# A change to a kernel

A Trainium2 kernel in raw Bass. Each change is traced through the code before it is run; then its result is given, and at the end why.

## The inputs

From the reference program:

~~~python
D_MODEL = 1024
BATCH = 1
SEQ = 256
DEPTH = 2
HEAD_DIM = 64
SWA_Q_HEADS = 8
SWA_KV_HEADS = 2
SWA_WINDOW = 128
SB_HEADS = 8
SB_Q_BLOCK = 128
MOBA_HEADS = 8
MOBA_BLOCK = 256
MOBA_TOPK = 3
MOBA_Q_CHUNK = 16
BRANCH_WIDTH = 512
N_BRANCHES = 3
D_FF = 2816
CONV_WIDTH = 3
ROPE_THETA = 10000.0
RMS_EPS = 1e-6
IN_SIZES = (
    SWA_Q_HEADS * HEAD_DIM, SWA_KV_HEADS * HEAD_DIM, SWA_KV_HEADS * HEAD_DIM,
    SB_HEADS * HEAD_DIM, SB_HEADS * HEAD_DIM, SB_HEADS * HEAD_DIM,
    MOBA_HEADS * HEAD_DIM, MOBA_HEADS * HEAD_DIM, MOBA_HEADS * HEAD_DIM,
    N_BRANCHES * D_MODEL,
)
D_IN = sum(IN_SIZES)
CHUNK = 64
Q_BLOCK = 128
ROPE_BASE = 10000.0
LN_EPS = 1e-5
NEG = -1e30
RET_HEADS = 4
RET_DIM = 64
RET_W = RET_HEADS * RET_DIM
MLA_HEADS = 8
MLA_NOPE = 64
MLA_ROPE = 32
MLA_V = 64
MLA_Q_RANK = 256
MLA_KV_RANK = 128
MLA_W = MLA_HEADS * MLA_V
MLSTM_HEADS = 4
MLSTM_DIM = 64
MLSTM_W = MLSTM_HEADS * MLSTM_DIM
MLSTM_CONV = 4
MIX_W = RET_W + MLA_W + MLSTM_W
TOP_K = 2
def setup_inputs(seed=0):
    out = dict(first_inputs(seed))
    for name, value in second_inputs(seed + 1).items():
        if name != "x":
            out[name + "_2"] = value
    return out
def setup_inputs(seed=0):
    import zlib
    import numpy as np
    out = dict(_drawn_inputs(seed))
    spreads = {}
    factors = {'norm_mix': 2.988,
     'sinks': 4.243,
     'conv_b': 4.336,
     'ret_gn_w_2': 27.938,
     'mla_q_norm_w_2': 8.0,
     'mla_kv_norm_w_2': 8.0,
     'mlstm_conv_b_2': 7.128,
     'mlstm_b_i_2': 24.879,
     'mlstm_gn_w_2': 32.802,
     'ln1_w_2': 3.454,
     'ln1_b_2': 3.196,
     'ln2_w_2': 3.613,
     'ln2_b_2': 3.276}
    for name, (base, spread) in spreads.items():
        noise = np.random.default_rng([zlib.crc32(name.encode()), seed]).standard_normal(out[name].shape)
        drawn = base * np.exp(spread * noise) if base else spread * noise
        out[name] = jnp.asarray(drawn.astype(out[name].dtype))
    for name, factor in factors.items():
        out[name] = (out[name] * factor).astype(out[name].dtype)
    return out
~~~

## The kernel

This version passes the check below. Parts that the changes do not touch are left out, as marked.

~~~python
import itertools
from contextlib import ExitStack, contextmanager
import numpy as np
import concourse.bass as bass
from concourse import mybir
F32 = mybir.dt.float32
F32R = mybir.dt.float32r
I32 = mybir.dt.int32
ALU = mybir.AluOpType
ACT = mybir.ActivationFunctionType
AX = mybir.AxisListType
P = 128
S = 256
TT = S // P
D = 1024
KT = D // P
DEPTH = 2
# ... lines 18 to 20 left out
N_EXP = 8
CH = 2048
RAW = 6
AHEAD = 3
NEG = -1e30
# ... lines 26 to 31 stand in the diff
                 "x_turned": 1, "y_free": 1}
FREE_AT_START.update({f"bank_free{i}": 1 for i in range(8)})
class Waits:
# ... lines 35 to 43 left out
    def next(self, sem, n=1):
        return self._count(sem.name, n, FREE_AT_START.get(sem.name, 0))
    def reuse(self, sem):
        return self._count("reuse " + sem.name, 1, 0)
    def all_free(self, sem):
        return self._count("reuse " + sem.name, 0, FREE_AT_START[sem.name])
    def skip(self, sem, n):
        self._count(sem.name, n, 0)
    def product_done(self, behind=0):
# ... lines 53 to 55 left out
        before, turns, chunk, rings = dict(self.passed), dict(self.turns), self.chunk, self.rings
# ... lines 57 to 82 left out
    at, out = 0, {}
# ... lines 84 to 87 left out
SHARED_TABLES = [("ident", P), ("rot64", P), ("cos64", S), ("sin64", S)]
A_TABLES, A_COLS = table_columns(SHARED_TABLES + [
    ("band", S), ("causal", S), ("before01", 3 * P), ("before", 3 * P), ("tri", P), ("ones", P)])
B_TABLES, B_COLS = table_columns(SHARED_TABLES + [
# ... lines 92 to 97 left out
COUNT = 12
UNITS = 12
# ... lines 100 to 102 left out
class Memory:
    def __init__(self, nc, ctx):
        def sb(name, shape, dt=F32):
            return ctx.enter_context(nc.sbuf_tensor(name, shape, dt))
        def sem(name):
            return ctx.enter_context(nc.semaphore(name))
# ... lines 109 to 117 left out
        self.nat = sb("nat", [P, TT, D])
        self.arena = sb("arena", [P, 7680])
# ... lines 120 to 123 left out
        self.small = sb("small", [P, 256])
        self.units = sb("units", [P, COUNT + 1], I32)
        self.places = sb("places", [P, 2 * TT], I32)
        self.token_rows = nc.dram_tensor("token_rows", (UNITS * P, D), F32, kind="Internal").ap()
        self.unit_rows = nc.dram_tensor("unit_rows", (UNITS * P, D), F32, kind="Internal").ap()
        self.zeros = sb("zeros", [P, P], F32R)
        self.bank = [ctx.enter_context(nc.psum_tensor(f"bank{i}", [P, 512], F32))[:] for i in range(8)]
# ... lines 131 to 134 left out
        self.to_act = [sem(f"to_act{i}") for i in range(8)]
        self.to_dve = [sem(f"to_dve{i}") for i in range(8)]
        self.free = [sem(f"bank_free{i}") for i in range(8)]
# ... lines 138 to 144 left out
        self.rows2_loaded = sem("rows2_loaded")
# ... lines 146 to 148 left out
        self.rstd_in = sem("rstd_in")
        self.rstd = sem("rstd")
# ... lines 151 to 184 left out
        self.picks_ready = sem("picks_ready")
        self.x_here = sem("x_here")
        self.result_ready = sem("result_ready")
        self.h_rows = sem("h_rows")
        self.y_rows = sem("y_rows")
        self.blank = sem("blank")
        self.blanked = sem("blanked")
        self.places_ready = sem("places_ready")
        self.scattered = sem("scattered")
        self.x_rows = sem("x_rows")
# ... lines 195 to 200 stand in the diff
        self.logw_ready = sem("logw_ready")
        self.gate_in = sem("gate_in")
        self.gate_out = sem("gate_out")
# ... lines 204 to 212 left out
    def tab(self, tables, name, a=0, b=None):
        lo, hi = tables[name]
        return self.tables[:, lo + a:hi if b is None else lo + b]
class Engine:
    def __init__(self, nc, mem, engine, isa, before=None):
        self.nc, self.m, self.eng, self.isa = nc, mem, engine, isa
        self.w = before.w if before else Waits(engine)
class Tensor(Engine):
    def __init__(self, nc, mem, engine, isa, before=None):
# ... lines 222 to 224 left out
    def bank(self, b):
        if b in self.known:
            self.known.remove(b)
        else:
            self.eng.wait_ge(self.m.free[b], self.w.reuse(self.m.free[b]))
        return self.m.bank[b]
    def chunk(self):
        slot, _, number = self.w.take()
# ... lines 233 to 262 left out
        bank, zeros = self.bank(b), self.m.zeros[:]
# ... lines 264 to 266 left out
    def used(self, last):
        last.then_inc(self.m.w_used, 1)
    def stay_warm(self, n=WARM):
        bank, zeros = self.bank(0), self.m.zeros[:]
        for _ in range(n):
# ... lines 272 to 274 left out
        bank, zeros = self.bank(0), self.m.zeros[:]
        for _ in range(WARM):
# ... lines 277 to 280 left out
        for half in range(2):
# ... lines 282 to 296 left out
        bank = self.bank(b)
# ... lines 298 to 301 left out
    def turn_rows(self, src, banks, ident, tiles=KT):
# ... lines 303 to 312 left out
        bank = self.bank(b)
        last = self.isa.matmul(bank[:, 0:n * S], rot, src, start=True, stop=True)
        last.then_inc(m.to_dve[b], 1)
    def scores(self, b, parts):
        bank = self.bank(b)
        for at, q0, n in ((0, 0, P), (P, P, S)):
# ... lines 319 to 325 left out
        bank = self.bank(b)
# ... lines 327 to 388 left out
class Scalar(Engine):
    def settle(self):
        self.eng.drain()
    def split(self, n=1):
        m = self.m
        for _ in range(n):
            slot, loads, _ = self.w.take()
            self.eng.wait_ge(m.raw_full[slot], loads * 16)
            self.isa.copy(m.w_hi[:, slot, :], m.raw[:, slot, :]).then_inc(m.hi_ready, 1)
    def squares(self, halves=(0, 1)):
        m = self.m
        for half in halves:
# ... lines 401 to 423 left out
    def exp_pair(self, pair, sinks):
        m = self.m
        first = 4 * (pair % 2)
# ... lines 427 to 457 left out
class Vector(Engine):
    def settle(self):
        self.eng.drain()
    def split(self, n=1):
        m = self.m
        for _ in range(n):
            slot, _, number = self.w.take()
            self.eng.wait_ge(m.hi_ready, number + 1)
            self.isa.tensor_tensor(m.w_lo[:, slot, :], m.raw[:, slot, :], m.w_hi[:, slot, :].bitcast(F32),
                                   ALU.subtract).then_inc(m.lo_ready, 1)
    def low_half(self, half, banks, hi, lo, scales=None):
# ... lines 469 to 506 left out
    def maxima(self, h, mask, first, banks=4):
# ... lines 508 to 517 left out
        last.then_inc(m.free[b], 1)
    def subtrahends(self, pair, mask, scale, sink=None, banks=4):
        m = self.m
        self.scale = scale
        first = 4 * (pair % 2)
# ... lines 523 to 533 left out
    def divided(self, pair, sink=None):
        m = self.m
        first = 4 * (pair % 2)
# ... lines 537 to 565 left out
    def oT_low(self, pair, tile0, out=(6, 7)):
# ... lines 567 to 569 left out
        self.isa.tensor_tensor(m.oT_lo[:, tile0 + pair, :], m.bank[b][:, 0:S],
                               m.oT_hi[:, tile0 + pair, :].bitcast(F32), ALU.subtract).then_inc(m.free[b], 1)
class Pool(Engine):
# ... lines 573 to 581 stand in the diff
                self.isa.indirect_dma_start(m.token_rows, bass.IndirectOffsetOnAxis(m.places[:, i:i + 1], 0),
                                            m.x[:, t, :], None).then_inc(m.scattered, 16)
        self.eng.wait_ge(m.scattered, w.next(m.scattered, 16 * 2 * TT))
        with w.repeat(units, POOL_UNIT) as u:
            self.eng.wait_ge(m.x_turned, w.reuse(m.x_turned))
            self.eng.dma_start(x_rows(m), m.token_rows[bass.ds(u * P + P, P)]).then_inc(m.x_rows, 16)
            self.eng.wait_ge(m.y_rows, w.next(m.y_rows))
# ... lines 589 to 598 stand in the diff
        n = a[1] - a[0]
        self.eng.wait_ge(m.rstd_in, self.w.next(m.rstd_in))
        self.isa.tensor_tensor(m.small[:, b:b + n], m.small[:, a[0]:a[1]], m.small[:, HALF:HALF + n], ALU.pow) \
            .then_inc(m.rstd, 1)
# ... lines 603 to 624 left out
class TensorA(Tensor):
    def layer(self, layer):
        m, w = self.m, self.w
        ident, rot = m.tab(A_TABLES, "ident"), m.tab(A_TABLES, "rot64")
# ... lines 629 to 651 left out
        for part, _ in enumerate(self.unit(4, 0)):
            if part == 3:
                self.eng.wait_ge(m.oT_ready, w.next(m.oT_ready))
        for part, _ in enumerate(self.unit(5, 4)):
# ... lines 656 to 661 left out
    def two_by_halves(self, banks, src, turn_banks, ident, roots=None):
# ... lines 663 to 665 left out
        for i, bank in enumerate(banks):
# ... lines 667 to 672 left out
        for i, (bank, c) in enumerate(zip(banks, chunks)):
# ... lines 674 to 679 left out
        for half in range(2):
# ... lines 681 to 705 left out
        last = self.rows([m.bank[4], m.bank[5]], c, D, hid, 2, 0, total, opened=j > 0)
# ... lines 707 to 724 left out
    def inputs(self, job):
        m, hT = self.m, (self.m.hT_hi, self.m.hT_lo)
        kind, _, b = job
# ... lines 728 to 732 left out
        bank, c = self.bank(b), self.chunk()
# ... lines 734 to 740 left out
    def stick_beside_inputs(self, rot):
# ... lines 742 to 758 left out
        def rotation(job):
            _, tile, _ = job
# ... lines 761 to 794 left out
        for half in range(2):
# ... lines 796 to 832 left out
        last = self.rows([m.bank[4], m.bank[5]], c, D, hid, 2, 0, total, opened=True)
# ... lines 834 to 882 left out
    def turned_half(self, half, banks, hi, scales=None):
# ... lines 884 to 886 left out
        for _ in range(n):
# ... lines 888 to 996 left out
def gate_rows(m, t):
    return a_tile(m, GATE_ROWS + 2 * t, 2)
# ... lines 999 to 1006 left out
class VectorA(Vector):
    def layer(self, layer):
# ... lines 1009 to 1021 left out
        first = 1 if layer == 0 else 0
# ... lines 1023 to 1072 left out
        last = self.isa.tensor_copy(m.roots(0), row)
# ... lines 1074 to 1078 left out
    def scaled_out(self, job, behind=0):
        m = self.m
        _, tile, b = job
# ... lines 1082 to 1091 left out
    def stick_beside_inputs(self, tile0, cos, sin):
        m = self.m
        neg = m.tab(A_TABLES, "before")
        def rope(job):
            _, tile, _ = job
# ... lines 1097 to 1161 left out
        at = BIASES[u // 2] * S + 512 * (u % 2)
# ... lines 1163 to 1173 left out
        half = u % 2
# ... lines 1175 to 1184 left out
    def add_half(self, half, products=None):
# ... lines 1186 to 1210 left out
    def hidden(self, p, j, ahead=0):
        m = self.m
        gate = hidden_gate(m).rearrange("p (a b) -> p a b", a=2)
        value = hidden_value(m)
        s = j % 3
        for b, dst, half in ((2 * p, gate, 0), (2 * p + 1, value, 1)):
# ... lines 1217 to 1244 left out
B_MIXER = 17
UNIT = 6 * EXP_STEPS
FIXED = DEPTH * (A_LAYER + B_MIXER) + 3 * FF_SUBS + 1
SHARED = B_TABLES["rot32"][0]
ALPHA = (2 * DEPTH) ** 0.25
LN1, LN2 = 0, 2 * D
QKV_NORM, GN, CONV4, BIAS_I, BIAS_F, B_PARAMS = 0, 3, 7, 27, 28, 29
ST, MV, VAR, RSTD8 = 96, 80, 64, 72
# ... lines 1253 to 1274 left out
class TensorB(TensorA):
    def mixer(self):
        m, w = self.m, self.w
        ident = m.tab(B_TABLES, "ident")
# ... lines 1279 to 1285 left out
        for half in range(2):
            self.used(self.rows(banks, self.chunk(), 384, hT, 4, 4 * half, KT, n=384))
        bank = self.bank(4)
# ... lines 1289 to 1309 left out
        self.used(self.rows([self.bank(1), self.bank(0)], c, D, ckv, 1, 0, 1, col=512))
# ... lines 1311 to 1318 left out
        bank = self.bank(b)
# ... lines 1320 to 1380 left out
    def states(self, ident):
# ... lines 1382 to 1421 left out
        self.used(products(acc[1], chunk, LATENT, False, which=(3,)))
# ... lines 1423 to 1425 left out
        products(acc[1], chunk, OTHERS, True, (0,)).then_inc(m.to_dve[2], 1)
        self.used(products(acc[1], chunk, OTHERS, True, (1,)))
    def key_rows(self, q, k, heads):
        m = self.m
        for h in heads:
# ... lines 1431 to 1433 left out
            self.isa.matmul(bank[:, S:S + P], kh[:, P:S], qh[:, P:S], start=False, stop=True,
                            skip_group_check=True).then_inc(m.to_dve[h], 1)
    def out_rows(self, v_of, n, to):
        m = self.m
        banks = [self.bank(6), self.bank(7)]
        for h in range(4):
# ... lines 1440 to 1443 left out
            first = mm(banks[0][:, at], pt[:, 0:P], v_of(0, h), start=True, stop=True, skip_group_check=True)
            mm(banks[1][:, at], pt[:, P:S], v_of(0, h), start=True, stop=False, skip_group_check=True)
            last = mm(banks[1][:, at], pt[:, S:S + P], v_of(1, h), start=False, stop=True, skip_group_check=True)
        first.then_inc(to[0], 1)
        last.then_inc(to[1], 1)
    def route(self):
        m, w = self.m, self.w
        logits = [self.bank(b)[:, 0:N_EXP] for b in range(TT)]
        self.used(self.rows(logits, self.chunk(), N_EXP, (m.hT_hi, m.hT_lo), KT, 0, KT, n=N_EXP))
        self.eng.wait_ge(m.selected, w.next(m.selected))
        bank = self.bank(2)
        below, ones = m.tab(B_TABLES, "below"), m.tab(B_TABLES, "ones")
# ... lines 1456 to 1460 left out
        mm(bank[:, 16:24], ones, sel[0], start=True, stop=False, skip_group_check=True)
        mm(bank[:, 16:24], ones, sel[1], start=False, stop=True, skip_group_check=True).then_inc(m.placed, 1)
    def experts(self):
# ... lines 1464 to 1486 stand in the diff
        for j, b in enumerate((6, 7)):
            bank = self.bank(b)
            for k in range(4 * j, 4 * j + 4):
                for t in range(TT):
                    last = self.isa.matmul(bank[:, (k % 4) * P:(k % 4 + 1) * P], m.x[:, t, k * P:(k + 1) * P],
                                           picks(m, t), start=t == 0, stop=t == TT - 1, skip_group_check=True)
            last.then_inc(m.to_act[b], 1)
    def turn_unit_rows(self):
# ... lines 1495 to 1497 left out
        for k in range(KT):
            last = self.isa.transpose(banks[k // 4][:, (k % 4) * P:(k % 4 + 1) * P], x_rows(m)[:, k * P:(k + 1) * P],
                                      m.tab(B_TABLES, "ident"))
            if k == 3:
                last.then_inc(m.to_act[6], 1)
        last.then_inc(m.to_act[7], 1)
    def rows_up(self, b):
        m = self.m
        bank = self.bank(b)
        for half in range(2):
            self.used(self.rows([bank], self.chunk(), 512, (m.hT_hi, m.hT_lo), 4, 4 * half, KT))
    def turn_hidden(self):
        m = self.m
        self.eng.wait_ge(m.h_rows, self.w.next(m.h_rows))
        bank = self.bank(2)
        for k in range(4):
# ... lines 1514 to 1520 stand in the diff
        if step == 0:
            for b in (4, 5):
                self.bank(b)
        for c in range(2):
            if between and c:
                between()
            chunk = self.chunk()
            hid = tuple(a[:, at + 2 * c:at + 2 * c + 2, 0:P] for a in (m.oT_hi, m.oT_lo))
            for half in range(2):
                last = self.rows([m.bank[4 + half]], chunk, D, hid, 2, 0, 2 if step == EXP_STEPS - 1 and c else 3,
# ... lines 1531 to 1543 stand in the diff
    return m.probs[:, :, :].rearrange("p a b -> p (a b)")[:, 0:D]
def route_part(m, i, n=16):
    return m.arena[:, ROUTE + 16 * i:ROUTE + 16 * i + n]
def chosen(m, t):
    return route_part(m, 0)[:, 8 * t:8 * t + 8]
class ScalarB(ScalarA):
    def mixer(self, layer):
# ... lines 1551 to 1557 left out
        for t in range(TT):
# ... lines 1559 to 1564 left out
            self.eng.drain().then_inc(m.free[6 + t], 1)
# ... lines 1566 to 1584 left out
        self.isa.activation(l, l, ACT.Exp, scale=-1.0)
        self.settle()
        self.isa.activation(l, l, ACT.Ln, bias=1.0).then_inc(m.l_ready, 1)
# ... lines 1588 to 1635 left out
        for t in range(TT):
            self.eng.wait_ge(m.to_act[6 + t], w.next(m.to_act[6 + t]))
# ... lines 1638 to 1646 left out
        for t in range(TT):
            self.isa.activation(m.nat[:, t, 768:D], m.bank[4 + t][:, S:2 * S], ACT.Sigmoid).then_inc(m.free[4 + t], 1)
# ... lines 1649 to 1652 left out
    def conv_rows_out(self, b, i):
        m = self.m
        self.eng.wait_ge(m.w_used, self.w.product_done())
        self.isa.activation(conv_rows(m, i), m.bank[b], ACT.Copy).then_inc(m.free[b], 1)
        self.eng.drain().then_inc(m.conv_raw, 1)
    def decays(self, h):
        m = self.m
        bank, e = M_BANKS[h], decays(m, h)
        self.eng.wait_ge(m.to_act[bank], self.w.next(m.to_act[bank]))
# ... lines 1662 to 1664 left out
        last.then_inc(m.free[bank], 1)
# ... lines 1666 to 1674 left out
    def hidden(self, p, ahead=0):
# ... lines 1676 to 1680 left out
        self.eng.drain().then_inc(m.free[2 * p], 1)
        self.split(1 + ahead)
        self.eng.wait_ge(m.hid, self.w.next(m.hid))
        self.isa.copy(m.oT_hi[:, 2 * p:2 * p + 2, :], hidden_value(m)).then_inc(m.hid_hi, 1)
    def experts(self):
        m, w = self.m, self.w
        self.high_turned((0, 1, 2, 3), m.hT_hi)
        self.split(1)
        self.eng.wait_ge(m.d_ready, w.next(m.d_ready))
        d = route_part(m, 10, 2)
# ... lines 1691 to 1712 stand in the diff
            self.split(4)
            self.eng.wait_ge(m.w_used, self.w.product_done(1))
            self.eng.wait_ge(m.y_free, self.w.reuse(m.y_free))
            for half in range(2):
# ... lines 1717 to 1722 stand in the diff
        self.eng.wait_ge(m.w_used, self.w.product_done())
        self.isa.activation(g_rows(m), m.bank[0], ACT.Silu).then_inc(m.silu_done, 1)
        self.eng.drain().then_inc(m.free[0], 1)
    def hidden_turned(self, at=0):
        m = self.m
        self.eng.wait_ge(m.to_act[2], self.w.next(m.to_act[2]))
        self.isa.copy(m.oT_hi[:, at:at + 4, 0:P], by_head(m.bank[2])).then_inc(m.hid_hi, 1)
    def gathered(self):
        m = self.m
        for j, b in enumerate((6, 7)):
            self.eng.wait_ge(m.to_act[b], self.w.next(m.to_act[b]))
            self.isa.copy(m.hT_hi[:, 4 * j:4 * j + 4, 0:P], by_head(m.bank[b])).then_inc(m.act_hi, 1)
def decays(m, h):
    return m.arena[:, B_EXP + (h % 2) * 512:B_EXP + (h % 2) * 512 + 384]
class VectorB(VectorA):
    def normed_start(self):
# ... lines 1739 to 1747 left out
        self.eng.wait_ge(m.rstd, self.w.next(m.rstd))
# ... lines 1749 to 1752 left out
    def mixer(self, layer):
# ... lines 1754 to 1764 left out
        self.eng.drain().then_inc(m.rstd_in, 1)
        self.split(1)
        self.eng.wait_ge(m.rstd, w.next(m.rstd))
# ... lines 1768 to 1774 left out
        for i, at, bias in ((2, GATE_I, BIAS_I), (0, GATE_F, BIAS_F)):
            last = self.isa.tensor_scalar(gate_row(m, i), m.bank[4][at:at + 4, 0:S], par[at:at + 4, bias:bias + 1], None,
                                          ALU.add)
        last.then_inc(m.free[4], 1)
# ... lines 1779 to 1904 left out
    def head_stats(self, rows):
# ... lines 1906 to 1912 left out
        mv = m.small[:, MV:MV + 16].rearrange("p (i two) -> p i two", two=2)
        self.isa.tensor_scalar(m.small[:, VAR:VAR + 8], mv[:, :, 1], 1e-5, None, ALU.add).then_inc(m.rstd_in, 1)
    def head_norm(self, rows_of, col):
        m = self.m
        self.eng.wait_ge(m.rstd, self.w.next(m.rstd))
# ... lines 1918 to 1924 left out
    def scaled_half(self, half, banks, tokens=range(TT)):
        m = self.m
        c = slice(512 * half, 512 * half + 512)
        for t in tokens:
            b = banks[t]
            self.isa.scalar_tensor_tensor(m.x[:, t, c], m.x[:, t, c], ALPHA, m.bank[b], ALU.mult, ALU.add) \
                .then_inc(m.free[b], 1)
# ... lines 1932 to 1935 left out
    def normed_by_tokens(self, at, loaded, banks):
        m, w = self.m, self.w
        halves = (slice(0, 512), slice(512, D))
        def centered(t, c):
            self.isa.scalar_tensor_tensor(m.x[:, t, c], m.x[:, t, c], m.small[:, MV + 2 * t:MV + 2 * t + 1],
                                          m.arena[:, at + c.start:at + c.stop], ALU.subtract, ALU.mult)
        def finished(t, c):
            return self.isa.scalar_tensor_tensor(m.x[:, t, c], m.x[:, t, c], m.small[:, RSTD8 + t:RSTD8 + t + 1],
                                                 m.arena[:, at + D + c.start:at + D + c.stop], ALU.mult, ALU.add)
        for t in range(TT):
            if t == 0:
                self.eng.wait_ge(m.to_dve[banks[0]], w.next(m.to_dve[banks[0]]))
# ... lines 1948 to 1953 left out
            self.isa.tensor_scalar(m.small[:, VAR + t:VAR + t + 1], m.small[:, MV + 2 * t + 1:MV + 2 * t + 2], 1e-5, None,
                                   ALU.add).then_inc(m.rstd_in, 1)
            if t == 0:
                self.eng.wait_ge(loaded, w.next(loaded, 16))
                for c in halves:
                    centered(t, c)
        self.eng.wait_ge(m.rstd, w.next(m.rstd))
        finished(0, halves[0])
        centered(1, halves[0])
        self.settle()
        self.eng.wait_ge(m.rstd, w.next(m.rstd))
        finished(1, halves[0]).then_inc(m.nat_ready, 1)
        centered(1, halves[1])
# ... lines 1967 to 1994 stand in the diff
        self.hidden(0)
        with w.repeat((FF_SUBS - 1) // 2, DVE_SWIGLU_TURN):
# ... lines 1997 to 1999 left out
        self.eng.wait_ge(m.to_dve[4], w.next(m.to_dve[4]))
        self.scaled_half(0, (4, 5))
        self.normed_by_tokens(LN2, m.rows2_loaded, (6, 7))
    def hidden(self, p, ahead=0):
# ... lines 2004 to 2012 left out
        self.isa.tensor_tensor(m.oT_lo[:, 2 * p:2 * p + 2, :], hidden_value(m), m.oT_hi[:, 2 * p:2 * p + 2, :].bitcast(F32),
                               ALU.subtract).then_inc(m.hid_ready, 1)
        self.eng.drain().then_inc(m.free[2 * p + 1], 1)
    def route(self):
# ... lines 2017 to 2021 left out
        tt, ts = self.isa.tensor_tensor, self.isa.tensor_scalar
        sel, lg, gate, place = (route_part(m, i) for i in (0, 1, 2, 3))
        best, second, tmp = (route_part(m, i) for i in (4, 5, 6))
# ... lines 2025 to 2027 left out
        after, better, greater = (a.rearrange("p (t e j) -> p t e j", t=TT, e=8) for a in eights)
        for t in range(TT):
            self.isa.tensor_copy(lg[:, 8 * t:8 * t + 8], m.bank[t][:, 0:8]).then_inc(m.free[t], 1)
        slots = m.tab(B_TABLES, "slots")
        def by_tile(a):
            return a.rearrange("p (t e) -> p t e", t=TT)
        shape = [P, TT, 8, 8]
        mine, other = (by_tile(lg).unsqueeze(a).to_broadcast(shape) for a in (3, 2))
# ... lines 2036 to 2059 left out
        tt(d, vals[:, 2:4], vals[:, 0:2], ALU.subtract).then_inc(m.d_ready, 1)
        self.eng.wait_ge(m.placed, w.next(m.placed))
        self.isa.scalar_tensor_tensor(place, m.bank[2][:, 0:16], 1.0, sel, ALU.add, ALU.mult)
        self.isa.tensor_copy(counts, m.bank[2][:, 16:24]).then_inc(m.free[2], 1)
        self.settle()
        ts(place, place, -1.0, None, ALU.add)
        self.settle()
# ... lines 2067 to 2093 stand in the diff
        tt, ts = self.isa.tensor_tensor, self.isa.tensor_scalar
        place, best, second, beyond = (route_part(m, i) for i in (3, 4, 5, 6))
        d, s, rank = route_part(m, 10, 2), route_part(m, 11, 4), route_part(m, 14, 8)
        slots = m.tab(B_TABLES, "slots")
        eights = m.arena[:, ROUTE + 256:ROUTE + 384]
        start, further, rows = eights[:, 0:8], eights[:, 8:16], eights[:, 16:32]
# ... lines 2100 to 2110 stand in the diff
        self.settle()
        tt(rows, rows, beyond, ALU.add)
        self.settle()
        tt(chosen_rows[:, 0:16], best, rows, ALU.mult)
        tt(chosen_rows[:, 16:32], second, rows, ALU.mult)
# ... lines 2116 to 2120 left out
        self.eng.wait_ge(m.e_ready, w.next(m.e_ready))
        ts(s[:, 0:2], d, 1.0, None, ALU.add)
        self.settle()
# ... lines 2124 to 2129 stand in the diff
            self.eng.wait_ge(m.act_hi, self.w.next(m.act_hi))
            self.isa.tensor_tensor(m.hT_lo[:, 4 * j:4 * j + 4, 0:P], by_head(m.bank[b]),
                                   m.hT_hi[:, 4 * j:4 * j + 4, 0:P].bitcast(F32), ALU.subtract).then_inc(m.free[b], 1)
        self.eng.drain().then_inc(m.x_here, 1)
    def hidden_rows(self):
        m = self.m
        self.settle()
        self.eng.wait_ge(m.silu_done, self.w.next(m.silu_done))
        self.eng.wait_ge(m.w_used, self.w.product_done())
        self.isa.tensor_tensor(h_rows(m), g_rows(m), m.bank[1], ALU.mult).then_inc(m.h_rows, 1)
        self.eng.drain().then_inc(m.free[1], 1)
    def hidden_turned(self, at=0):
        m = self.m
        self.eng.wait_ge(m.hid_hi, self.w.next(m.hid_hi))
        self.isa.tensor_tensor(m.oT_lo[:, at:at + 4, 0:P], by_head(m.bank[2]), m.oT_hi[:, at:at + 4, 0:P].bitcast(F32),
                               ALU.subtract).then_inc(m.hid_ready, 1)
        self.eng.drain().then_inc(m.free[2], 1)
# ... lines 2147 to 2186 stand in the diff
ACT_SWIGLU_TURN = {"hid": 2, "chunks": 6}
DVE_SWIGLU_TURN = {"silu_done": 2, "hid_hi": 2, "chunks": 6}
PE_UNIT = {
    "reuse bank_free0": 7, "reuse bank_free1": 7, "reuse bank_free2": 7,
    "reuse bank_free4": 1, "reuse bank_free5": 1, "reuse bank_free6": 1, "reuse bank_free7": 1,
    "hid_ready": 7, "x_rows": 16, "x_here": 1, "h_rows": 7, "chunks": 42}
ACT_UNIT = {"to_act2": 7, "to_act6": 1, "to_act7": 1, "reuse h_rows": 7, "reuse y_free": 1, "chunks": 42}
DVE_UNIT = {"act_hi": 2, "silu_done": 7, "hid_hi": 7, "chunks": 42}
POOL_UNIT = {"reuse x_turned": 1, "y_rows": 1, "y_stored": 16}
def program(nc, inp, out):
    with ExitStack() as ctx:
# ... lines 2198 to 2200 left out
        def _(sp):
            w = Waits(sp)
            w.rings = 0
            sp.dma_start(m.x[:], inp["x"][0].rearrange("(t p) d -> p t d", p=P)).then_inc(m.x_loaded, 16)
            def load(chunk):
# ... lines 2206 to 2212 stand in the diff
            before = (DEPTH * A_LAYER + B_MIXER) // RAW + 1
            load(0)
            sp.dma_start(m.tables[:, 0:SHARED], inp["tables_a"][:, 0:SHARED]).then_inc(m.shared_loaded, 16)
            sp.dma_start(m.all_cols[:], inp["cols_a"]).then_inc(m.cols_loaded, 16)
            for j in range(1, RAW):
                load(j)
            with w.repeat(before - 1, {"chunks": RAW}) as i:
                for j in range(RAW):
                    load(i * RAW + (RAW + j))
            sp.wait_ge(m.blank, w.next(m.blank))
            for c in range(before * RAW, FIXED + RAW):
                load(c)
                if blanks:
# ... lines 2226 to 2237 stand in the diff
            sp.wait_ge(m.stored, w.next(m.stored, 16 * TT))
        @block.gpsimd
        def _(pool):
# ... lines 2241 to 2244 left out
            for sem in [m.hi_ready, m.lo_ready, m.w_used, m.probs_turned, m.weighed, m.h_rows, m.x_turned, m.y_free] + m.free:
# ... lines 2246 to 2264 left out
            for layer in range(DEPTH):
                e.power((CMS, CMS + 4), CRS)
                e.power((VAR, VAR + 8), RSTD8)
                e.power((VAR, VAR + 8), RSTD8)
                for at, loaded in ((LN1, m.rows_loaded), (LN2, m.rows2_loaded)):
                    pool.dma_start(m.arena[:, at:at + 2 * D], inp["norms"][layer, at:at + 2 * D].partition_broadcast(P)) \
                        .then_inc(loaded, 16)
                for t in range(TT):
                    e.power((VAR + t, VAR + t + 1), RSTD8 + t)
                if layer == 0:
                    for t in range(TT):
# ... lines 2276 to 2282 stand in the diff
            a.split(1)
            act.wait_ge(m.cols_loaded, 16)
            for layer in range(DEPTH):
# ... lines 2286 to 2293 left out
        def _(dve):
# ... lines 2295 to 2310 left out
        def _(pe):
# ... lines 2312 to 2340 left out
    before = i[:, None] < i[None, :]
# ... lines 2342 to 2344 left out
        ident=np.eye(P), rot64=rotation(DH // 2), cos64=cos, sin64=sin,
        band=np.concatenate([window, causal], 1), causal=np.concatenate([0 * one, causal], 1),
        before01=np.concatenate([before, one, before], 1),
        before=np.concatenate([np.where(before, 0.0, NEG), 0 * one, np.where(before, 0.0, NEG)], 1),
# ... lines 2349 to 2375 left out
    for half in range(2):
# ... lines 2377 to 2398 left out
    before = i[:, None] < i[None, :]
# ... lines 2400 to 2416 left out
    def add(w, k):
        out.extend(chunk_of(w[a:a + k]) for a in range(0, w.shape[0], k))
# ... lines 2419 to 2445 left out
        for half in range(2):
# ... lines 2447 to 2495 left out
~~~

## The check

Each version is built for the chip and then run in the instruction-level simulator with its race detector on. The run must end, and the outputs must be finite and agree with the reference within bounds. A version can fail by a data race, a semaphore race, a deadlock, NaN or inf, wrong values, a read of memory that it has not written, or a refusal by the build. The simulator fills memory that was never written with NaN and refuses most reads of bytes that still belong to an earlier tile. The race detector takes semaphore waits and drains, with what follows from them, as order. Queue order serves between TensorE's matmuls and transposes, except in the row-tile case below; on another engine it does not order a compute instruction's write after an earlier compute instruction's read, whatever the distance. It also counts as data races, when nothing orders them, two engines on one PSUM bank and 32-partition quadrant, reads included; two matmuls from different row tiles of one tiling mode into one bank and quadrant; and two Pool instructions in which different Q7 cores both read or both write the same 16 partitions, the cores being counted from each operand's start partition. A wait on an engine's compute instruction covers its earlier compute instructions. Most reads of SBUF or PSUM bytes last written under another tensor's name are refused, padding included.

## Change 1, to the kernel above

~~~diff
--- before.py
+++ after.py
@@ -26,6 +26,7 @@
 SCALE = DH**-0.5
 FF_SUBS = D_FF // 256
 EXP_STEPS = D_EXP // 512
+LAST_EXPERT = N_EXP - 1
 A_LAYER = 15 + 18 + 6 + 3 * FF_SUBS
 assert A_LAYER % RAW == 0
 FREE_AT_START = {"hi_ready": RAW, "lo_ready": RAW, "w_used": RAW, "probs_turned": 4, "weighed": 2, "h_rows": 1,
@@ -195,6 +196,9 @@
         self.x_turned = sem("x_turned")
         self.y_stored = sem("y_stored")
         self.y_free = sem("y_free")
+        self.y_last = sem("y_last")
+        self.picks_turned = sem("picks_turned")
+        self.shares_used = sem("shares_used")
         self.shares = [sem(f"shares{t}") for t in range(TT)]
         self.n_ready = sem("n_ready")
         self.lom_ready = sem("lom_ready")
@@ -573,9 +577,9 @@
     def experts(self):
         m, w = self.m, self.w
         self.eng.wait_ge(m.units_ready, w.next(m.units_ready))
-        units = self.isa.value_load(m.units[0:1, COUNT:COUNT + 1], min_val=8, max_val=11)
+        units = self.isa.value_load(m.units[0:1, COUNT:COUNT + 1], min_val=7, max_val=10)
         self.eng.wait_ge(m.places_ready, w.next(m.places_ready))
-        self.eng.wait_ge(m.blanked, w.next(m.blanked, 16 * (UNITS - 1 + UNITS - N_EXP)))
+        self.eng.wait_ge(m.blanked, w.next(m.blanked, 16 * (UNITS - 1 + UNITS - LAST_EXPERT)))
         for which in range(2):
             for t in range(TT):
                 i = 2 * which + t
@@ -589,10 +593,13 @@
             self.eng.dma_start(m.unit_rows[bass.ds(u * P, P)], y_rows(m)).then_inc(m.y_stored, 16)
             self.eng.wait_ge(m.y_stored, w.next(m.y_stored, 16))
             self.eng.sem_inc(m.y_free, 1)
+        self.eng.wait_ge(m.picks_turned, w.next(m.picks_turned))
         for t in range(TT):
+            if t:
+                self.eng.wait_ge(m.shares_used, w.next(m.shares_used))
             for which in range(2):
                 i = 2 * which + t
-                self.isa.indirect_dma_start(share(m, which, t), None, m.unit_rows,
+                self.isa.indirect_dma_start(share(m, which), None, m.unit_rows,
                                             bass.IndirectOffsetOnAxis(m.places[:, i:i + 1], 0)).then_inc(m.shares[t], 16)
     def power(self, a, b):
         m = self.m
@@ -1464,23 +1471,47 @@
         m, w = self.m, self.w
         self.gather()
         self.eng.wait_ge(m.units_ready, w.next(m.units_ready))
-        units = self.isa.value_load(m.units[0:1, COUNT:COUNT + 1], min_val=8, max_val=11)
+        units = self.isa.value_load(m.units[0:1, COUNT:COUNT + 1], min_val=7, max_val=10)
         self.eng.wait_ge(m.x_here, w.next(m.x_here))
         with w.repeat(units, PE_UNIT):
-            self.rows_up(0)
-            self.rows_up(1)
-            for step in range(EXP_STEPS - 2):
-                self.rows_up(0)
-                self.turn_hidden()
-                self.rows_up(1)
-                self.rows_down(step)
-            self.rows_up(0)
-            self.turn_hidden()
-            self.rows_up(1)
+            self.unit_steps()
             self.turn_unit_rows()
             self.rows_down(EXP_STEPS - 2, self.turn_hidden, m.x_turned)
             self.rows_down(EXP_STEPS - 1)
             self.eng.wait_ge(m.x_here, w.next(m.x_here))
+        self.unit_steps(self.turn_picks)
+        self.rows_down(EXP_STEPS - 2, self.turn_hidden)
+        self.rows_down(EXP_STEPS - 1, ends=(m.to_act[4], m.to_act[5]))
+        self.rows_to_tokens()
+    def unit_steps(self, first=lambda: None):
+        self.rows_up(0)
+        self.rows_up(1)
+        first()
+        for step in range(EXP_STEPS - 2):
+            self.rows_up(0)
+            self.turn_hidden()
+            self.rows_up(1)
+            self.rows_down(step)
+        self.rows_up(0)
+        self.turn_hidden()
+        self.rows_up(1)
+    def turn_picks(self):
+        m = self.m
+        self.eng.wait_ge(m.picks_ready, self.w.next(m.picks_ready))
+        bank = self.bank(3)
+        for t in range(TT):
+            last = self.isa.transpose(bank[:, t * P:(t + 1) * P], picks(m, t), m.tab(B_TABLES, "ident"))
+        last.then_inc(m.to_act[3], 1)
+    def rows_to_tokens(self):
+        m = self.m
+        self.eng.wait_ge(m.picks_turned, self.w.next(m.picks_turned))
+        for t in range(TT):
+            for half in range(2):
+                if t == 0:
+                    self.eng.wait_ge(m.y_last, self.w.next(m.y_last))
+                b = TOKEN_BANKS[2 * t + half]
+                self.isa.matmul(self.bank(b), turned_picks(m, t), y_rows(m)[:, 512 * half:512 * half + 512],
+                                start=True, stop=True).then_inc(m.to_dve[b], 1)
     def gather(self):
         m = self.m
         self.eng.wait_ge(m.picks_ready, self.w.next(m.picks_ready))
@@ -1514,7 +1545,7 @@
             last = self.isa.transpose(bank[:, k * P:(k + 1) * P], h_rows(m)[:, k * P:(k + 1) * P],
                                       m.tab(B_TABLES, "ident"))
         last.then_inc(m.to_act[2], 1)
-    def rows_down(self, step, between=None, behind=None):
+    def rows_down(self, step, between=None, behind=None, ends=None):
         m = self.m
         at = LAST_HIDDEN if step == EXP_STEPS - 1 else 0
         self.eng.wait_ge(m.hid_ready, self.w.next(m.hid_ready))
@@ -1531,13 +1562,17 @@
                                  col=512 * half, opened=step > 0 or c > 0)
                 if behind is not None and c == half == 0:
                     last.then_inc(behind, 1)
-            self.used(last)
+                if ends is not None and c:
+                    last.then_inc(ends[half], 1)
+            if ends is None or c == 0:
+                self.used(last)
 def arena_part(at, n):
     return lambda m, t=0: m.arena[:, at + t * n:at + (t + 1) * n]
-picks = arena_part(0, P)
+picks, turned_picks = arena_part(0, P), arena_part(2 * P, P)
 g_rows, h_rows = arena_part(768, 512), arena_part(1280, 512)
 ROUTE = 4 * D + 48
 LAST_HIDDEN = 4
+TOKEN_BANKS = (0, 1, 3, 6)
 def x_rows(m):
     return m.nat[:, 0, :]
 def y_rows(m):
@@ -1691,22 +1726,11 @@
         self.isa.activation(d, d, ACT.Exp).then_inc(m.e_ready, 1)
         self.gathered()
         self.eng.wait_ge(m.units_ready, w.next(m.units_ready))
-        units = self.isa.value_load(m.units[0:1, COUNT:COUNT + 1], min_val=8, max_val=11)
+        units = self.isa.value_load(m.units[0:1, COUNT:COUNT + 1], min_val=7, max_val=10)
         self.eng.preload_act_table(ACT.Silu)
         self.split(1)
         with w.repeat(units, ACT_UNIT):
-            self.split(1)
-            self.gate_rows()
-            self.split(2)
-            for _ in range(EXP_STEPS - 2):
-                self.split(2)
-                self.gate_rows()
-                self.hidden_turned()
-                self.split(4)
-            self.split(2)
-            self.gate_rows()
-            self.hidden_turned()
-            self.split(2)
+            self.unit_steps()
             self.gathered()
             self.split(1)
             self.hidden_turned(LAST_HIDDEN)
@@ -1717,6 +1741,33 @@
                 self.isa.copy(y_rows(m)[:, 512 * half:512 * half + 512], m.bank[4 + half]) \
                     .then_inc(m.free[4 + half], 1)
             self.eng.drain().then_inc(m.y_rows, 1)
+        self.unit_steps(self.picks_out)
+        self.split(1)
+        self.hidden_turned(LAST_HIDDEN)
+        self.split(1)
+        self.eng.wait_ge(m.y_free, self.w.reuse(m.y_free))
+        for half in range(2):
+            self.eng.wait_ge(m.to_act[4 + half], self.w.next(m.to_act[4 + half]))
+            self.isa.copy(y_rows(m)[:, 512 * half:512 * half + 512], m.bank[4 + half]).then_inc(m.y_last, 1)
+    def unit_steps(self, first=lambda: None):
+        self.split(1)
+        self.gate_rows()
+        self.split(2)
+        first()
+        for _ in range(EXP_STEPS - 2):
+            self.split(2)
+            self.gate_rows()
+            self.hidden_turned()
+            self.split(4)
+        self.split(2)
+        self.gate_rows()
+        self.hidden_turned()
+        self.split(2)
+    def picks_out(self):
+        m = self.m
+        self.eng.wait_ge(m.to_act[3], self.w.next(m.to_act[3]))
+        self.isa.copy(m.arena[:, 2 * P:4 * P], m.bank[3][:, 0:2 * P]).then_inc(m.free[3], 1)
+        self.eng.drain().then_inc(m.picks_turned, 1)
     def gate_rows(self):
         m = self.m
         self.eng.wait_ge(m.h_rows, self.w.reuse(m.h_rows))
@@ -1967,28 +2018,6 @@
         finished(0, halves[1])
         self.settle()
         finished(1, halves[1]).then_inc(m.nat_ready, 1)
-    def row_stats(self, half):
-        m = self.m
-        for t in range(TT):
-            i = ST + 12 * t + 6 * half
-            self.isa.bn_stats(m.small[:, i:i + 6], m.x[:, t, 512 * half:512 * half + 512])
-    def layer_norm(self, at, ready):
-        m = self.m
-        self.settle()
-        for t in range(TT):
-            self.isa.bn_aggr(m.small[:, MV + 2 * t:MV + 2 * t + 2], m.small[:, ST + 12 * t:ST + 12 * t + 12])
-        self.settle()
-        mv = m.small[:, MV:MV + 4].rearrange("p (i two) -> p i two", two=2)
-        self.isa.tensor_scalar(m.small[:, VAR:VAR + 2], mv[:, :, 1], 1e-5, None, ALU.add).then_inc(m.rstd_in, 1)
-        self.eng.wait_ge(m.rstd, self.w.next(m.rstd))
-        self.eng.wait_ge(m.rows2_loaded, self.w.next(m.rows2_loaded, 16))
-        for t in range(TT):
-            x = m.x[:, t, :]
-            self.isa.scalar_tensor_tensor(x, x, m.small[:, MV + 2 * t:MV + 2 * t + 1], m.arena[:, at:at + D],
-                                          ALU.subtract, ALU.mult)
-            self.settle()
-            self.isa.scalar_tensor_tensor(x, x, m.small[:, RSTD8 + t:RSTD8 + t + 1], m.arena[:, at + D:at + 2 * D],
-                                          ALU.mult, ALU.add).then_inc(ready, 1)
     def feed_forward(self):
         m, w = self.m, self.w
         self.low_turned((0, 1, 2, 3), m.hT_hi, m.hT_lo)
@@ -2067,27 +2096,28 @@
         for t in range(TT):
             self.isa.tensor_scalar(picks(m, t), slots, place[:, 8 * t:8 * t + 1], None, ALU.is_equal)
         self.eng.drain().then_inc(m.picks_ready, 1)
-        full, rank = (route_part(m, i, 8) for i in (13, 14))
+        full, rank, from_last = (route_part(m, i, 8) for i in (13, 14, 15))
         ts(full, counts, float(P), None, ALU.is_gt)
-        self.isa.tensor_copy(m.units[:, 0:8], slots[:, 0:8])
-        self.isa.tensor_scalar(m.units[:, 11:12], slots[:, 0:1], 0.0, None, ALU.mult)
+        self.isa.tensor_copy(m.units[:, 0:LAST_EXPERT], slots[:, 0:LAST_EXPERT])
+        self.isa.tensor_scalar(m.units[:, 10:12], slots[:, 0:2], 0.0, float(LAST_EXPERT), ALU.mult, ALU.add)
         self.settle()
         one = m.tab(B_TABLES, "ones")[:, 0:8]
         self.isa.tensor_tensor_scan(rank, one, full, 0.0, ALU.mult, ALU.add)
         self.settle()
-        ts(m.units[:, COUNT:COUNT + 1], rank[:, 7:8], 8.0, None, ALU.add)
+        ts(m.units[:, COUNT:COUNT + 1], rank[:, 7:8], float(LAST_EXPERT), None, ALU.add)
+        ts(from_last, slots[:, 0:8], -float(LAST_EXPERT), None, ALU.add)
         shape = [P, 3, 8]
         mine = eights[1][:, 0:24].rearrange("p (k e) -> p k e", k=3)
         tt(mine, rank.unsqueeze(1).to_broadcast(shape), slots[:, 1:4].unsqueeze(2).to_broadcast(shape), ALU.is_equal)
         self.settle()
         tt(mine, mine, full.unsqueeze(1).to_broadcast(shape), ALU.mult)
         self.settle()
-        tt(mine, mine, slots[:, 0:8].unsqueeze(1).to_broadcast(shape), ALU.mult)
+        tt(mine, mine, from_last.unsqueeze(1).to_broadcast(shape), ALU.mult)
         self.settle()
         rests = eights[2][:, 0:3]
         self.isa.tensor_reduce(rests, mine, AX.X, ALU.add)
         self.settle()
-        self.isa.tensor_copy(m.units[:, 8:11], rests)
+        ts(m.units[:, LAST_EXPERT:LAST_EXPERT + 3], rests, float(LAST_EXPERT), None, ALU.add)
         self.eng.drain().then_inc(m.units_ready, 1)
     def rows_of_tokens(self):
         m, w = self.m, self.w
@@ -2100,11 +2130,12 @@
         chosen_rows, at = eights[:, 32:64], eights[:, 64:68]
         def by_tile(a):
             return a.rearrange("p (t e) -> p t e", t=TT)
-        self.isa.scalar_tensor_tensor(further, rank, 6.0, slots[:, 0:8], ALU.add, ALU.subtract)
-        ts(start, slots[:, 0:8], float(P), None, ALU.mult)
+        ts(start[:, 0:LAST_EXPERT], slots[:, 0:LAST_EXPERT], float(P), None, ALU.mult)
+        ts(start[:, LAST_EXPERT:8], rank[:, 7:8], float(LAST_EXPERT), float(P), ALU.add, ALU.mult)
+        ts(further, rank, LAST_EXPERT - 2.0, float(P), ALU.add, ALU.mult)
         ts(beyond, place, P - 0.5, None, ALU.is_gt)
         self.settle()
-        ts(further, further, float(P), None, ALU.mult)
+        tt(further, further, start, ALU.subtract)
         tt(by_tile(rows), by_tile(place), start.unsqueeze(1).to_broadcast([P, TT, 8]), ALU.add)
         self.settle()
         tt(by_tile(beyond), by_tile(beyond), further.unsqueeze(1).to_broadcast([P, TT, 8]), ALU.mult)
@@ -2124,6 +2155,12 @@
         self.isa.reciprocal(s[:, 0:2], s[:, 0:2])
         self.settle()
         tt(s[:, 2:4], s[:, 0:2], d, ALU.mult)
+        self.settle()
+        share7 = route_part(m, 9, 4)
+        tt(share7[:, 0:2], s[:, 0:2], by_tile(best)[:, :, LAST_EXPERT], ALU.mult)
+        tt(share7[:, 2:4], s[:, 2:4], by_tile(second)[:, :, LAST_EXPERT], ALU.mult)
+        self.settle()
+        tt(share7[:, 0:2], share7[:, 0:2], share7[:, 2:4], ALU.add)
     def gathered(self):
         m = self.m
         for j, b in enumerate((6, 7)):
@@ -2147,40 +2184,92 @@
     def experts(self):
         m, w = self.m, self.w
         self.eng.wait_ge(m.units_ready, w.next(m.units_ready))
-        units = self.isa.value_load(m.units[0:1, COUNT:COUNT + 1], min_val=8, max_val=11)
+        units = self.isa.value_load(m.units[0:1, COUNT:COUNT + 1], min_val=7, max_val=10)
         self.gathered()
         self.rows_of_tokens()
         with w.repeat(units, DVE_UNIT):
+            self.unit_steps()
+            self.gathered()
+            self.hidden_turned(LAST_HIDDEN)
             self.split(4)
-            self.hidden_rows()
-            for _ in range(EXP_STEPS - 2):
-                self.split(2)
-                self.hidden_turned()
-                self.split(2)
-                self.hidden_rows()
-                self.split(2)
+        place = route_part(m, 3)
+        for t in range(TT):
+            e = 8 * t + LAST_EXPERT
+            self.isa.tensor_scalar(picks(m, t), m.tab(B_TABLES, "slots"), place[:, e:e + 1], None, ALU.is_equal)
+        self.eng.drain().then_inc(m.picks_ready, 1)
+        self.unit_steps(self.scaled_rows, self.shares_in(0, 0), self.shares_in(0, 1), lambda: None,
+                        self.shares_in(1, 0), self.shares_in(1, 1))
+        self.hidden_turned(LAST_HIDDEN)
+        self.split(1)
+        self.result()
+    def unit_steps(self, *beside):
+        self.split(4)
+        self.hidden_rows()
+        for step in range(EXP_STEPS - 2):
             self.split(2)
             self.hidden_turned()
             self.split(2)
             self.hidden_rows()
-            self.gathered()
-            self.hidden_turned(LAST_HIDDEN)
-            self.split(4)
+            if beside:
+                beside[step]()
+            self.split(2)
+        self.split(2)
+        self.hidden_turned()
+        self.split(2)
+        self.hidden_rows()
+        if beside:
+            beside[EXP_STEPS - 2]()
+    def scaled_rows(self):
+        m = self.m
         for t in range(TT):
             self.isa.tensor_scalar(m.x[:, t, :], m.x[:, t, :], ALPHA, None, ALU.mult)
-        for t in range(TT):
+    def shares_in(self, t, which):
+        m = self.m
+        gate = route_part(m, 11, 4)[:, 2 * which + t:2 * which + t + 1]
+        def add():
             self.settle()
-            self.eng.wait_ge(m.shares[t], w.next(m.shares[t], 32))
-            for which in range(2):
-                i = 2 * which + t
-                gate = route_part(m, 11, 4)[:, i:i + 1]
-                self.isa.scalar_tensor_tensor(m.x[:, t, :], share(m, which, t), gate, m.x[:, t, :], ALU.mult, ALU.add)
-                self.settle()
-        for half in range(2):
-            self.row_stats(half)
-        self.layer_norm(LN2, m.result_ready)
-def share(m, which, t):
-    return m.nat[:, t, :] if which == 0 else m.arena[:, t * D:(t + 1) * D]
+            if which == 0:
+                self.eng.wait_ge(m.shares[t], self.w.next(m.shares[t], 32))
+            last = self.isa.scalar_tensor_tensor(m.x[:, t, :], share(m, which), gate, m.x[:, t, :], ALU.mult, ALU.add)
+            if which:
+                last.then_inc(m.shares_used, 1)
+        return add
+    def result(self):
+        m, w = self.m, self.w
+        share7 = route_part(m, 9, 4)
+        def var_of(t):
+            for half in range(2):
+                b = TOKEN_BANKS[2 * t + half]
+                x = m.x[:, t, 512 * half:512 * half + 512]
+                self.eng.wait_ge(m.to_dve[b], w.next(m.to_dve[b]))
+                self.isa.scalar_tensor_tensor(x, m.bank[b], share7[:, t:t + 1], x, ALU.mult, ALU.add)
+            self.settle()
+            for half in range(2):
+                i = ST + 12 * t + 6 * half
+                self.isa.bn_stats(m.small[:, i:i + 6], m.x[:, t, 512 * half:512 * half + 512])
+            self.settle()
+            self.isa.bn_aggr(m.small[:, MV + 2 * t:MV + 2 * t + 2], m.small[:, ST + 12 * t:ST + 12 * t + 12])
+            self.settle()
+            self.isa.tensor_scalar(m.small[:, VAR + t:VAR + t + 1], m.small[:, MV + 2 * t + 1:MV + 2 * t + 2], 1e-5, None,
+                                   ALU.add).then_inc(m.rstd_in, 1)
+        def centered(t):
+            self.isa.scalar_tensor_tensor(m.x[:, t, :], m.x[:, t, :], m.small[:, MV + 2 * t:MV + 2 * t + 1],
+                                          m.arena[:, LN2:LN2 + D], ALU.subtract, ALU.mult)
+        def finished(t):
+            self.settle()
+            self.eng.wait_ge(m.rstd, w.next(m.rstd))
+            self.isa.scalar_tensor_tensor(m.x[:, t, :], m.x[:, t, :], m.small[:, RSTD8 + t:RSTD8 + t + 1],
+                                          m.arena[:, LN2 + D:LN2 + 2 * D], ALU.mult, ALU.add).then_inc(m.result_ready, 1)
+        self.settle()
+        self.eng.wait_ge(m.rows2_loaded, w.next(m.rows2_loaded, 16))
+        var_of(0)
+        centered(0)
+        var_of(1)
+        finished(0)
+        centered(1)
+        finished(1)
+def share(m, which):
+    return m.nat[:, which, :]
 PE_FFN_TURN = {
     "reuse bank_free0": 1, "reuse bank_free1": 1, "reuse bank_free2": 1, "reuse bank_free3": 1,
     "hid_ready": 2, "chunks": 6}
@@ -2206,7 +2295,7 @@
                 raw, _, number = w.take()
                 sp.wait_ge(m.w_used, number + 1)
                 sp.dma_start(m.raw[:, raw, :], inp["weights"][chunk]).then_inc(m.raw_full[raw], 16)
-            blanks = [(m.token_rows, u) for u in range(1, UNITS)] + [(m.unit_rows, u) for u in range(N_EXP, UNITS)]
+            blanks = [(m.token_rows, u) for u in range(1, UNITS)] + [(m.unit_rows, u) for u in range(LAST_EXPERT, UNITS)]
             def blank(rows, unit):
                 sp.dma_start(rows[unit * P:(unit + 1) * P].rearrange("p (n c) -> p n c", n=4),
                              m.all_cols[:, BLANK].unsqueeze(1).to_broadcast([P, 4, D // 4])).then_inc(m.blanked, 16)
@@ -2226,12 +2315,14 @@
                     blank(*blanks.pop(0))
             assert not blanks
             sp.wait_ge(m.units_ready, w.next(m.units_ready))
-            units = sp.value_load(m.units[0:1, COUNT:COUNT + 1], min_val=8, max_val=11)
+            units = sp.value_load(m.units[0:1, COUNT:COUNT + 1], min_val=7, max_val=10)
             with w.repeat(units, {"chunks": UNIT}) as u:
                 for at, first, end in ((0, RAW, UNIT), (1, 0, RAW)):
                     expert = sp.value_load(m.units[0:1, bass.ds(u + at, 1)], min_val=0, max_val=N_EXP - 1)
                     for j in range(first, end):
                         load(expert * UNIT + (FIXED + j))
+            for j in range(RAW, UNIT):
+                load(LAST_EXPERT * UNIT + FIXED + j)
             for t in range(TT):
                 sp.wait_ge(m.result_ready, w.next(m.result_ready))
                 sp.dma_start(out[0, t * P:(t + 1) * P], m.x[:, t, :]).then_inc(m.stored, 16)
@@ -2276,7 +2367,8 @@
                         e.power((VAR + t, VAR + t + 1), RSTD8 + t)
                 else:
                     e.experts()
-                    e.power((VAR, VAR + 2), RSTD8)
+                    for t in range(TT):
+                        e.power((VAR + t, VAR + t + 1), RSTD8 + t)
         @block.scalar
         def _(act):
             a = ScalarA(nc, m, act, nc.scalar)
~~~

### Trace

1. Hunks in order.
 - `LAST_EXPERT` = 7; semaphores `y_last`, `picks_turned`, `shares_used`.
 - Pool: unit bounds 7..10, one more blank, gathers gated by `picks_turned` and `shares_used`, `share` loses `t`.
 - PE: `unit_steps`, a static last unit, `turn_picks` (bank 3), `rows_to_tokens` (banks 0, 1, 3, 6), `ends` in `rows_down`; `turned_picks` at arena 256:512.
 - ACT: last unit, `picks_out`, `y_last`.
 - DVE: `row_stats` and `layer_norm` removed; `units` and row numbers changed; `share7` in route part 9; second `picks`; new `result`.
 - SP: blanks from unit 7, a static tail of loads; Pool: `power` per tile.

2. The unit table. Columns 0:7 hold 0..6, 7:10 hold `rests` + 7, 10:12 hold 7, and column 12 holds the full count + 7. With two picks for each of 256 tokens, 512 assignments allow at most three experts above 128 (3·129 = 387, 4·129 = 516), so the count is 7..10. With no full expert `rests` is 0 and column 7 reads 7. With expert 3 full, `from_last` is −4 and column 7 reads 3, while column 8 reads 7. SP reads `u + 1` ≤ 10, so the entry after the last looped unit is always 7. The prefetch of six chunks is then expert 7's, and `for j in range(RAW, UNIT)` loads its other 36. The table closes.

3. Row numbers. For e < 7 `start` is 128e, and for e = 7 it is 128·(count of full experts + 7), the block after the looped units. A token beyond 128 gets place + start + (rank+5)·128 − start, which equals (7 + rank − 1)·128 + (place − 128), the rest unit. The highest block is 10 of 12. `further` and `start` are written before a `settle` and subtracted after it. Nothing is off here.

4. Does expert 7 count twice? Its first-128 tokens gather from `unit_rows` block `units`, which no `y_rows` store reaches. Blanks cover blocks 7..11 and Pool waits for 16·(11+5) on `blanked`, so that gather returns the blank value. Their contribution then comes through `share7`. A token of expert 7 beyond 128 has no 1 in `picks`, since `slots` is compared with place, so the product gives 0 and the gather gives the rest unit. Sixteen blanks fit in the 218 − 162 = 56 fixed loads.

5. Input rows of the last unit. Pool at u = units − 1 loads block `units`; PE's last loop trip runs `turn_unit_rows` on it and waits `x_here`. The static unit starts with expert 7's rows in `hT`, and unused rows are blank rather than unwritten.

6. Chunk counts. EXP_STEPS is 42/6 = 7. PE in the last unit takes 28 up + 14 down = 42. ACT `unit_steps` splits 1 + 2 + 5·6 + 4 = 37, then 1 + 1, giving 39. DVE splits 4 + 5·6 + 4 = 38, then 1, also 39. Both therefore need to enter three ahead, which is the value of `AHEAD`. ACT shows two `split(1)` calls in `experts`; the earlier splits and the body of `product_done` are left out. Can a three-chunk lead fit the waits? DVE's last `hidden_rows` could require up to chunk 39, which is the first half of `rows_down(5)`, before `between`; PE reaches it without that `h_rows`. The printed counts agree with each other.

7. The missing `used` on the final chunk. `if ends is None or c == 0` skips one `w_used`. SP loads nothing afterwards, and the end of ACT waits on `to_act[4]` and `to_act[5]` instead of `product_done(1)`. Each is raised by that half's last matmul at c = 1. ACT reads bank 4 while PE may write bank 5, different banks.

8. The picks. DVE rewrites arena 0:256 after its first `gathered`, which waited `act_hi` after the PE gathers, so the old readers are done. The drain raises `picks_ready` to its second value. PE transposes into bank 3, ACT copies to arena 256:512, and the drain raises `picks_turned`. `g_rows` starts at 768 and LN2 at 2048, so neither overlaps. The operands are F32 with `ident`, as in `turn_unit_rows`.

9. `nat` as share buffer. nat[:, 0] is `x_rows`, last read by PE's transposes in the last loop trip. Pool gathers only after `picks_turned`, which follows later PE transposes through ACT. For t = 1 the same two rows are overwritten after `shares_used`; that comes from the second add of t = 0, and a wait on it covers the first add. Storage of the last `y_rows` was waited in the loop.

10. Is there a cycle? DVE's step 1 waits `shares[0]`, Pool waits `picks_turned`, ACT waits bank 3, and PE waits `picks_ready`, raised before DVE entered the unit. Pool's t = 1 gather needs DVE step 2, and DVE needs t = 1 only at step 4. `beside` has six entries for indices 0..5. No cycle forms.

11. `m.x`. `scaled_rows` writes x; the scatter DMAs that read x were waited by Pool before the first `x_rows` load, which leads through PE and ACT to DVE's `act_hi`. Each add begins with `settle`, and `result` opens with one.

12. Last products. ACT waits `y_free` for the previous store before writing `y_rows`, then raises `y_last` per half. PE waits 1, then 2; t = 1 is covered. Banks 0, 1, 3, 6 were freed by `gate_rows`, `hidden_rows`, `picks_out` and `gathered`. The dtype of `probs` is left out.

13. `result`. Each add has one PSUM operand, which the Trainium skill's PSUM page allows for VectorE. Adds, `bn_stats`, `bn_aggr` and the variance are each separated by `settle`. `centered(0)` writes x after those drains, and `finished` drains first. Pool issues two `power` calls on separate columns, and the two `rstd` waits take them in order. `rows2_loaded` is waited once, and arena 2048:4096 is no longer near any share. `share7` is computed after `settle` from `s`, `best` and `second`. Hidden users of part 9 cannot be seen, but the printed operands stay intact.

14. Waits after a runtime loop. Code after `w.repeat(units, ...)` now waits on loop semaphores such as `h_rows`, so values must contain units times the per-unit count. The body of `repeat` is left out. Per-unit dictionaries still match: seven of banks 0, 1 and 2, and 42 chunks.

15. Weighing: no printed line gives a fault. The riskiest new access is the overwrite of `nat` by the t = 1 gathers, closed by `self.eng.wait_ge(m.shares_used, w.next(m.shares_used))`. The remaining doubt is the lead of three chunks and the unseen `repeat`. The forecast is a pass.

Verdict before the run: it passes the check (chance of passing: 72 in 100).

### Result

The version deadlocked.

~~~text
DeadlockException: Deadlock detected!
simulate(): machine quiescent with 10 timeline(s) still parked — deadlock:
  The program has branches, so an instruction said to be still to come may never run.
  Core 0: ACT is stuck at I-2976 (TensorCopy, kernel.py:401): raw_full2 (Sem102) is 1456 and must be >= 1472. Everything found on this core that adds to it has run; SP I-855 (DMACopy, kernel.py:2297) is the last in program order.
  Core 0: PE is stuck at I-16340 (RegisterAlu, just before kernel.py:1513): y_last (Sem193) is 0 and must be >= 1. ACT I-2981 (TensorCopy, kernel.py:1751) would add 1, but comes 3 instructions after I-2976, where ACT is stuck; 1 more instruction would add to it.
  Core 0: PL is stuck at I-1064 (TensorTensor, kernel.py:608): rstd_in (Sem144) is 17 and must be >= 18. DVE I-6502 (TensorScalarPtr, kernel.py:2253) would add 1, but comes 8 instructions after I-6493, where DVE is stuck; 1 more instruction would add to it.
  Core 0: DVE is stuck at I-6493 (TensorScalarPtr, kernel.py:2245): to_dve0 (Sem117) is 34 and must be >= 35. PE I-16342 (Matmult, kernel.py:1513) would add 1, but comes 1 instruction after I-16340, where PE is stuck.
  Core 0: SP
~~~

## Trying a fix

ACT waits at a `split` copy for `raw_full2` >= 1472, 92 loads of slot 2; SP made 91. `FIXED` is 212, so seven looped units plus the static one give 212 + 8·42 = 548 chunks. ACT asks for a 549th. Step 6 gave ACT a lead of three. In `experts`, `split(1)` then `gate_rows` must cover the two chunks of `rows_up(0)`; if the left-out `product_done` subtracts `AHEAD`, which is likely, lead + 1 − 3 = 2, so the lead is four. DVE's `split(4)` before `hidden_rows` gives three. The static unit therefore needs 38 ACT splits and 39 DVE splits; change 1 wrote 37 + 1 + 1 for ACT. Before `y_last`, the surplus blocks PE, then DVE and Pool. The repair must drop one ACT split; the second goes, since the first keeps the loop's order. DVE's stays.

~~~diff
--- before.py
+++ after.py
@@ -1745,5 +1745,4 @@
         self.split(1)
         self.hidden_turned(LAST_HIDDEN)
-        self.split(1)
         self.eng.wait_ge(m.y_free, self.w.reuse(m.y_free))
         for half in range(2):
~~~

ACT then makes 38 splits and ends on chunk 548, which SP loads once chunk 542 is used, well before the last `turn_hidden`. It reaches the two copies that raise `y_last`, PE's final products start, and DVE and Pool follow. DVE had already passed its own 39 splits, so its total fits. The new risk is what the hang hid: the values of `share7`, the last products and the order in `result`. The printed waits and drains cover these, so a pass is likely. Chance of passing: 87 in 100.

The patched version passed the check.

The patch cures the fault. The run confirms that one ACT split was surplus and that nothing hidden behind the hang fails the check; the patched version was not run on a chip. The lead of four was read from the left-out `product_done`, but the message bears it out: the copy that raises `y_last` comes three instructions after the stuck one, so ACT hangs in its last split, and 212 + 7·42 + 4 + 39 = 549. No order is added, and no overlap or part of the change is given up; no printed place shows the same slip.

## Why change 1 failed

A wait can end only if the increment it needs is issued: across the kernel, an engine may split no more chunks than SP loads. That follows from the code and the message. Before the change, SP's last loop trip prefetched `RAW` chunks that PE never used, and they covered ACT's lead. A chip would hang too: the Trainium skill's page on debugging hangs lists unsatisfiable semaphore waits. That is not run.

The trace in hindsight. Step 6 went wrong. It summed ACT and DVE to 39 each and concluded "Both therefore need to enter three ahead, which is the value of `AHEAD`". Equal sums were taken as proof of equal leads, and neither lead was derived.

The loop offers a second test, if `product_done` means chunks split minus `AHEAD` minus `behind`. ACT's `product_done(1)` after 42 splits must cover the whole unit, which a lead of four does and a lead of three does not: 4 + 42 − 3 − 1 = 42.

Step 6 also misplaced DVE's last `hidden_rows`: on that reading it needs 3 + 38 − 3 = 38 chunks, the end of `rows_up`, before `rows_down`. Step 10 looked only for a cycle, but this deadlock is a load that never comes.

To carry over. When a software-pipelined loop gets a peeled last pass, derive each engine's lead from its own waits inside the loop, and check that lead plus peeled splits covers the chunks that the pass uses and does not exceed those loaded for it. Here both are 42.
